# A change to a kernel

A Trainium2 kernel in raw Bass. Each change is traced through the code before it is run; then its result is given, and at the end why.

## The inputs

From the reference program:

~~~python
D_MODEL = 1024
BATCH = 1
SEQ = 1024
DEPTH = 1
DEC_BATCH = 1
DEC_SEQ = 64
PAST_LEN = 2048
CHUNK = 64
N_META = 16
EPS = 1e-6
D_POOL = D_MODEL // 2
POOL_WINDOWS = (2, 4, 8, 16)
N_POOL_GROUPS = len(POOL_WINDOWS)
POOL_GROUP_DIM = D_POOL // N_POOL_GROUPS
POOL_PAD = max(POOL_WINDOWS) - 1
GLA_HEADS = 4
GLA_DK = D_MODEL // 16
GLA_DV = D_MODEL // 8
D_QK = GLA_HEADS * GLA_DK
D_V = GLA_HEADS * GLA_DV
GATE_RANK = 16
GATE_TAU = 16.0
D_MIX = D_POOL + D_V
IN_SPLITS = (D_POOL, D_POOL + D_QK, D_POOL + 2 * D_QK, D_POOL + 2 * D_QK + D_V, D_POOL + 2 * D_QK + 2 * D_V)
D_IN = D_POOL + 2 * D_QK + 2 * D_V + GATE_RANK
N_GROUPS = 4
EXPERTS_PER_GROUP = 8
N_EXPERTS = N_GROUPS * EXPERTS_PER_GROUP
D_EXPERT = D_MODEL // 2
MOE_BLOCK = 128
kernel_name = 'hybrid_pool_gla_hiermoe_stream_step'
_drawn_inputs = setup_inputs
def setup_inputs(seed: int = 0) -> dict:
    key = jax.random.key(seed)
    ks = jax.random.split(key, 24)
    n = lambda i, shape: jax.random.normal(ks[i], shape, jnp.float32)
    return {
        'x_prompt': n(0, (BATCH, SEQ, D_MODEL)),
        'x_sample': n(1, (DEC_BATCH, DEC_SEQ, D_MODEL)),
        'state_pool': n(2, (DEPTH, DEC_BATCH, POOL_PAD, D_POOL)),
        'state_gla': n(3, (DEPTH, DEC_BATCH, GLA_HEADS, GLA_DK, GLA_DV)),
        'meta_tokens': n(4, (N_META, D_MODEL)),
        'norm_mix': 1.0 + 0.02 * n(5, (DEPTH, D_MODEL)),
        'w_in': n(6, (DEPTH, D_MODEL, D_IN)) * D_MODEL ** -0.5,
        'w_gate_up': n(7, (DEPTH, GATE_RANK, D_QK)) * GATE_RANK ** -0.5,
        'b_gate': 0.1 * n(8, (DEPTH, D_QK)),
        'w_pool': n(9, (DEPTH, N_POOL_GROUPS, POOL_GROUP_DIM, POOL_GROUP_DIM)) * POOL_GROUP_DIM ** -0.5,
        'pool_scale': 1.0 + 0.02 * n(10, (DEPTH, D_POOL)),
        'gla_norm': 1.0 + 0.02 * n(11, (DEPTH, D_V)),
        'w_out': n(12, (DEPTH, D_MIX, D_MODEL)) * D_MIX ** -0.5,
        'norm_ffn': 1.0 + 0.02 * n(13, (DEPTH, D_MODEL)),
        'w_router_group': n(14, (DEPTH, D_MODEL, N_GROUPS)) * D_MODEL ** -0.5,
        'b_router_group': 0.01 * n(15, (DEPTH, N_GROUPS)),
        'w_router_expert': n(16, (DEPTH, D_MODEL, N_EXPERTS)) * D_MODEL ** -0.5,
        'b_router_expert': 0.01 * n(17, (DEPTH, N_EXPERTS)),
        'w_expert_gate': n(18, (DEPTH, N_EXPERTS, D_MODEL, D_EXPERT)) * D_MODEL ** -0.5,
        'w_expert_up': n(19, (DEPTH, N_EXPERTS, D_MODEL, D_EXPERT)) * D_MODEL ** -0.5,
        'w_expert_down': n(20, (DEPTH, N_EXPERTS, D_EXPERT, D_MODEL)) * D_EXPERT ** -0.5,
        'norm_final': 1.0 + 0.02 * n(21, (D_MODEL,)),
    }
def setup_inputs(seed=0):
    import zlib
    import numpy as np
    out = dict(_drawn_inputs(seed))
    spreads = {}
    factors = {'gla_norm': 8.667,
     'b_router_group': 64.0,
     'b_router_expert': 5.051,
     'norm_final': 7.523,
     'pool_scale': 5.149,
     'norm_ffn': 2.994}
    for name, (base, spread) in spreads.items():
        noise = np.random.default_rng([zlib.crc32(name.encode()), seed]).standard_normal(out[name].shape)
        drawn = base * np.exp(spread * noise) if base else spread * noise
        out[name] = __import__('jax').numpy.asarray(drawn.astype(out[name].dtype))
    for name, factor in factors.items():
        out[name] = (out[name] * factor).astype(out[name].dtype)
    return out
~~~

## The kernel

This version passes the check below. Parts that the changes do not touch are left out, as marked.

~~~python
from contextlib import ExitStack
import concourse.bass as bass
from concourse import mybir
import numpy as np
F32 = mybir.dt.float32
BF16 = mybir.dt.bfloat16
I32 = mybir.dt.int32
ALU = mybir.AluOpType
ACT = mybir.ActivationFunctionType
AX = mybir.AxisListType
P = 128
D = 1024
KD = D // P
SEQ = 1024
SAMPLE = 64
CHUNK = 64
META = 16
PADS = CHUNK - META
TILES = (SAMPLE + PADS + META + SEQ) // P
EPS = 1e-6
D_POOL = D // 2
WINDOWS = (2, 4, 8, 16)
NG = len(WINDOWS)
HIST = max(WINDOWS) - 1
HEADS = 4
DK = D // 16
DV = D // 8
PAIRS = HEADS // 2
D_QK = HEADS * DK
D_V = HEADS * DV
RANK = 16
TAU = 16.0
D_IN = D_POOL + 2 * D_QK + 2 * D_V + RANK
U0, Q0, K0, V0, R0, Z0 = (0, D_POOL, D_POOL + D_QK, D_POOL + 2 * D_QK, D_POOL + 2 * D_QK + D_V, D_POOL + 2 * D_QK + 2 * D_V)
GROUPS = 4
PER_GROUP = 8
NE = GROUPS * PER_GROUP
FF = D // 2
KF = FF // P
NL = GROUPS + NE
BLOCK, STORE = 88, 96
TOKENS = SAMPLE + META + SEQ
PICKS = 2
EXTRA_PER_E = (TOKENS - 1) // BLOCK
EXTRA = (PICKS * TOKENS - 1) // BLOCK
PICK_ROWS = PICKS * TILES * P
EARLY_ROWS = PICK_ROWS - PICKS * P
OUT_ROWS = [SAMPLE] + [P] * (TILES - 1)
NO_ROW = 4096
QUEUES = 16
def gather_engine(slot):
    return 8 * (slot // 64) + slot // 4 % 8
def store_engine(slot):
    return slot * QUEUES // STORE
def slots_by_rank():
    load, free, order = [0] * QUEUES, list(range(BLOCK)), []
    while free:
        best = min(free, key=lambda j: (max(load[gather_engine(j)], load[store_engine(j)]), load[gather_engine(j)] + load[store_engine(j)], -j))
        load[gather_engine(best)] += 1
        load[store_engine(best)] += 1
        free.remove(best)
        order.append(best)
    return order
BIG = 3.0e38
SUMS_BUSY = 7
PE_TILES = {1: (0, 1), 3: (4, 5), 5: (6, 7), 7: (0, 1)}
PE_ORDER = sorted(PE_TILES)
DVE_ORDER = [i for i in range(TILES) if i not in PE_TILES]
START_BUSY, ROWS_BUSY = 54, 44
TG = 32
TG_AT = [(a, min(a + TG, BLOCK)) for a in range(0, BLOCK, TG)]
OWN = 3 * D // 8
REST = D // 4
REST_AT = [(6, 0), (7, 0), (6, REST)]
assert BLOCK <= STORE == P - TG == len(TG_AT) * TG and 2 * OWN + REST == D
_WIDTHS = [("ident", P), ("keep", PAIRS * P), ("causal", P), ("before", P), ("count_fix", NG * META),
           ("iota_block", STORE), ("iota_e", NE), ("first_g", GROUPS), ("first_e", PER_GROUP), ("pick", PICKS),
           ("valid", 1), ("block_edge", EXTRA_PER_E), ("iota_x", EXTRA), ("edge_x", EXTRA)]
COL = {}
# ... lines 80 to 83 left out
N_CONST = _at
def constants():
# ... lines 86 to 88 left out
    def put(name, v):
        c[:, COL[name][0]:COL[name][1]] = v
# ... lines 91 to 104 left out
    return c
def wait_parted(eng, sem, value, parted):
    eng.wait_ge(sem, value)
    if not isinstance(value, int):
        eng.sem_inc(parted, 1)
class Steps:
    def __init__(self, eng, sem):
        self.eng, self.sem, self.per, self.n, self.base = eng, sem, None, 0, 0
    def begin(self, i):
        self.n = 0
        self.base = i * self.per if self.per is not None else 0
    def __call__(self, ins):
        ins.then_inc(self.sem, 1)
        self.n += 1
    def settle(self):
        self.eng.wait_ge(self.sem, self.base + self.n)
    def then(self, ins):
        self(ins)
        self.settle()
    def end(self):
        assert self.per in (None, self.n)
        self.per = self.n
def build(nc, x_all, state_pool, state_gla, norm_mix, w_in, w_gate_up, b_gate, w_pool, pool_scale, gla_norm, w_out,
          norm_ffn, w_router, b_router, w_eg, w_eu, w_ed, norm_final, const,
          y_prompt, y_sample, pool_prompt, gla_prompt, pool_sample, gla_sample):
    hn_dram = nc.dram_tensor("hn_rows", (PICK_ROWS, D), F32, kind="Internal").ap()
    y_dram = nc.dram_tensor("pick_rows", (PICK_ROWS, D), F32, kind="Internal").ap()
    with ExitStack() as ctx:
        def sb(name, shape, dt=F32):
            return ctx.enter_context(nc.sbuf_tensor(name, shape, dt))
        def sem(name):
            return ctx.enter_context(nc.semaphore(name))
        bank = [ctx.enter_context(nc.psum_tensor(f"bank{n}", [P, 512], F32)) for n in range(8)]
        sc_bank, o_bank, kv_bank = (bank[5], bank[4]), (bank[4], bank[6]), (bank[3], bank[2])
        def o_of(r):
            return o_bank[r][:, 0:PAIRS * P].rearrange("p (a n) -> p a n", a=PAIRS)
        arena = sb("arena", [P, KD * D_IN + KD * D])
        w_in_sb = arena[:, 0:KD * D_IN].rearrange("p (k n) -> p k n", k=KD)
        w_out_sb = arena[:, KD * D_IN:KD * D_IN + KD * D].rearrange("p (k n) -> p k n", k=KD)
        EW = KD * FF
# ... lines 145 to 149 left out
        def con(name, rows=P):
            return cst[0:rows, COL[name][0]:COL[name][1]]
# ... lines 152 to 183 left out
        v_sb = kz_v[:, 2 * PAIRS * P:]
        sc = sb("sc", [P, HEADS, P])
# ... lines 186 to 212 left out
        M = sb("M", [P, PICKS, GROUPS, PER_GROUP])
        M_bf = sb("M_bf", [P, NE], BF16)
        M_tok = sb("M_tok", [P, PICKS, NE])
        R = sb("R", [P, NE])
# ... lines 217 to 227 left out
        NP = TILES * PICKS
        free_work = gate_work[:, :, :, :].rearrange("p s a n -> p (s a n)")
        at = [0, NP * NE, NP * NE + EXTRA * NE]
# ... lines 231 to 239 left out
        x_of = sb("x_of", [P, EXTRA])
        v_spare = kz_v[:, :]
        spare = window_work[:, :, :, :].rearrange("p s g n -> p (s g n)")
        lanes = [spare[:, 0:D], xs[:, :, :].rearrange("p k n -> p (k n)")]
        rows = [lanes[b][0:BLOCK, :] for b in range(2)]
        slotsT = [xnT[:, :, 0:STORE], hnT[:, :, 0:STORE]]
        rowsT = [xnT[:, :, 0:BLOCK], hnT[:, :, 0:BLOCK]]
        first_bank = (bank[0], bank[5])
        first_sel = gate_work[:, 0, 0, 0:BLOCK]
        sig = mixT[:, 0:3, :].rearrange("p k n -> p (k n)")
        gs = mixT[:, 3:6, :].rearrange("p k n -> p (k n)")
        hid = [osq[:, 0:3, :].rearrange("p k n -> p (k n)"), silu_r[:, 0:3, :].rearrange("p k n -> p (k n)")]
        ye = [v_spare[0:STORE, :], hs[0:STORE, :, :].rearrange("p k n -> p (k n)")]
        NH = KF * BLOCK
        assert NH <= 3 * P
        first_idx = sb("first_idx", [P, 1], I32)
        rows_idx = [sb(f"rows_idx{b}", [P, 1], I32) for b in range(2)]
        pick_idx = [sb(f"pick_idx{b}", [STORE, 1], I32) for b in range(2)]
        idx_xf = sb("idx_xf", [STORE, EXTRA])
        idx_xi = sb("idx_xi", [STORE, EXTRA], I32)
        x_lo = sb("x_lo", [P, EXTRA])
        x_hi = sb("x_hi", [P, EXTRA])
        x_at = sb("x_at", [P, 4])
        def lot(n):
            return arena[:, n * D:(n + 1) * D]
        y1 = [lot(2 * i) for i in range(TILES)]
        y2 = [lot(2 * i + 1) for i in range(TILES)]
        g_fin = lot(2 * TILES)
        fss = sb("fss", [P, TILES])
        fss_half = sb("fss_half", [P, len(PE_TILES)])
        diag = [lot(20)[:, n * P:(n + 1) * P] for n in range(PICKS * len(PE_TILES))]
        def half_row(h):
            return slice(h * D // 2, (h + 1) * D // 2)
        def outs_of(i):
            return i + 1 + len([n for n in PE_ORDER if n <= i])
        names = ("""ident_in consts_in gate_small_in state_small_in late_small_in xs_half_ready history_in x0_in x1_in x_rest_in w_z_in w_qk_in w_u_in w_r_in w_v_in
            w_out_in w_out_scaled hn_stored
            pe_xT pe_z pe_gate pe_qk pe_u pe_r pe_v pe_pool pe_kT pe_scores pe_kv pe_o pe_ones pe_wout pe_hT
            pe_router pe_rank pe_idx first_idx_ready first_sel_ready first_rows_zero pads_zero tile_out diag_ready pe_sums y_first_in lanes_skipped pe_half_out pe_own_T pe_first_rows pe_hist_T pe_small_T
            setup_dve setup_pool w_up_zero z_ready qk_ready ge_ready eb_ready enb_ready edec_ready u_ready er_ready v_ready kz_ready
            osq_ready rs_ready xs_ready hs_ready rexp_ready
            xnT_ready ga_ready cum_ready dec_ready qi_ready ki_ready kdec_ready sums_ready pooled_ready silu_ready
            mixp_ready mixo_ready h_added hnT_ready logits_ready routes_ready onehot_ready sc_ready sB_ready sA_ready idx_added
            u_kept own_added own_rstd_ready s_sample_ready pool_out_ready outs_stored idx_ready slots_ready
            parted dve_front dve_back dve_back_o dve_rank dve_once dve_moe dve_fin act_front act_back act_once act_fin history_kept pool_steps
            pe_eT rows_free pe_g pe_u2 pe_d sig_ready hid_ready eT_ready ye_ready row_idx_ready
            x_tab_dve x_tab_pe x_idx_ready x_w x_rows x_pe x_dve x_act x_stored x_pool pick_idx_ready
            fin_ready frstd_ready g_fin_in""").split()
        s = {n: sem(n) for n in names}
        g_in = [sem(f"g_in{b}") for b in range(2)]
        u_in = [sem(f"u_in{b}") for b in range(2)]
        d_in = [sem(f"d_in{b}") for b in range(2)]
        rows_in = [sem(f"rows_in{b}") for b in range(2)]
        ye_stored = [sem(f"ye_stored{b}") for b in range(2)]
        y_in = [sem(f"y_in{i}") for i in range(TILES)]
        w_in_v = w_in.rearrange("(p k) n -> p k n", k=KD)
        ZQ = 4
        ZC = P // ZQ
        GATE_SMALL, STATE_SMALL, LATE_SMALL = 1 + ZQ, 4, 7
        TABLE_STEPS = 10
        X_STEPS = 6
        YE_STEPS = 2 + len(TG_AT)
        block = ctx.enter_context(nc.Block())
        @block.sync
        def _(sp):
            x_tiles = x_all.rearrange("(t p) n -> p t n", p=P)
            sp.dma_start(h_all[:, 0, :], x_tiles[:, 0, :]).then_inc(s["x0_in"], 16)
            sp.dma_start(ident, const[:, COL["ident"][0]:COL["ident"][1]]).then_inc(s["ident_in"], 16)
            gate_small = [
                (b_gate_sb[:, :], b_gate.rearrange("(g p) -> p g", p=P)),
                *[(w_up_sb[q * ZC + ZC - RANK:(q + 1) * ZC, :], w_gate_up) for q in range(ZQ)],
            ]
            state_small = [
                (pool_in, state_pool),
                (sA[:, 0, :], state_gla[0:2].rearrange("h k v -> (h k) v")),
                (sA[:, 1, :], state_gla[2:4].rearrange("h k v -> (h k) v")),
                (w_pool_sb[:, :, :], w_pool.rearrange("g c d -> c g d")),
            ]
            late_small = [
                (mix_scale[:, 0:NG], pool_scale.rearrange("(g p) -> p g", p=P)),
                (mix_scale[:, NG:], gla_norm.rearrange("(g p) -> p g", p=P)),
                (g_ffn[:, :], norm_ffn.rearrange("(p k) -> p k", k=KD)),
                (w_r_sb[:, :, :], w_router.rearrange("(p k) n -> p k n", k=KD)),
                (b_r_sb[:, :], b_router.partition_broadcast(P)),
                (w_r_own[:, :, :], w_router.rearrange("(k p) n -> p k n", p=P)),
                (g_ffn_own[:, :], norm_ffn.rearrange("(k p) -> p k", p=P)),
            ]
            assert (len(gate_small), len(state_small), len(late_small)) == (GATE_SMALL, STATE_SMALL, LATE_SMALL)
            def load_w_in(name, a, b):
                sp.dma_start(w_in_sb[:, :, a:b], w_in_v[:, :, a:b]).then_inc(s[name], 16)
            with nc.allow_non_contiguous_dma("vectors of a few elements per partition"):
# ... lines 331 to 353 left out
            def load_weights(t, b):
# ... lines 355 to 359 left out
                if not isinstance(t, int):
                    sp.wait_ge(s["pe_u2"], 2 * (e - 1))
                sp.dma_start(wu[b], w_eu[bass.ds(e * D, D), :].rearrange("(p k) n -> p k n", k=KD)).then_inc(u_in[b], 16)
                if isinstance(t, int) and b == 1:
                    sp.wait_ge(rows_in[1], 16)
                if not isinstance(t, int):
                    sp.wait_ge(s["pe_d"], e - 1)
                sp.dma_start(wd[b], w_ed[bass.ds(e * FF, FF), :].rearrange("(k p) n -> p k n", p=P)).then_inc(d_in[b], 16)
            sp.wait_ge(s["pe_v"], TILES)
# ... lines 369 to 376 left out
            with sp.Fori(1, NE // 2) as t:
                for b in range(2):
                    sp.wait_ge(s["pe_g"], 2 * t + b - 1)
                    load_weights(t, b)
            sp.wait_ge(s["slots_ready"], 1)
            n_x = sp.value_load(steer[0:1, 0:1], min_val=0, max_val=EXTRA)
            sp.wait_ge(s["pe_d"], NE)
            with sp.If(n_x > 0):
                with sp.Fori(0, EXTRA) as n:
                    with sp.If(n < n_x):
# ... lines 387 to 389 left out
                        sp.dma_start(wd[0], w_ed[bass.ds(e * FF, FF), :].rearrange("(k p) n -> p k n", p=P)).then_inc(s["x_w"], 16)
                        wait_parted(sp, s["x_stored"], 16 * n + 16, s["parted"])
            sp.dma_start(g_fin, norm_final.partition_broadcast(P)).then_inc(s["g_fin_in"], 16)
            sp.wait_ge(s["pads_zero"], 16 * PICKS)
# ... lines 394 to 407 left out
        def _(pool):
            pool.memset(w_up_sb[:, :], 0.0).then_inc(s["w_up_zero"], 1)
            pool.memset(sc[:, :, :], 0.0).then_inc(s["setup_pool"], 1)
            pool.memset(sB[:, :, :], 0.0).then_inc(s["setup_pool"], 1)
            pool.memset(sum2[:, :, 0:1], 0.0).then_inc(s["setup_pool"], 1)
            pool.memset(idx_i[:, :], NO_ROW).then_inc(s["lanes_skipped"], 1)
            pool.memset(kz_v[:, PAIRS * P:2 * PAIRS * P], 0.0).then_inc(s["lanes_skipped"], 1)
            def windows(i, first=False):
                pool.wait_ge(s["u_ready"], i + 1)
                w = HIST + P
                g = s["pool_steps"]
                nc.gpsimd.tensor_tensor(sum2[:, :, 1:w], u_ext[:, :, 1:w], u_ext[:, :, 0:w - 1], ALU.add).then_inc(g, 1)
                pool.wait_ge(g, 3 * i + 1)
                nc.gpsimd.tensor_tensor(sum4[:, 1:, 3:w], sum2[:, 1:, 3:w], sum2[:, 1:, 1:w - 2], ALU.add).then_inc(g, 1)
                pool.wait_ge(g, 3 * i + 2)
                nc.gpsimd.tensor_tensor(sum2[:, 2:, 7:w], sum4[:, 2:, 7:w], sum4[:, 2:, 3:w - 4], ALU.add).then_inc(g, 1)
                pool.wait_ge(g, 3 * i + 3)
                nc.gpsimd.tensor_tensor(sum4[:, 3:, 15:w], sum2[:, 3:, 15:w], sum2[:, 3:, 7:w - 8], ALU.add).then_inc(s["sums_ready"], 1)
# ... lines 426 to 429 left out
            def gather(t, b):
# ... lines 431 to 437 left out
                else:
                    index = rows_idx[b][:, :]
                    nc.gpsimd.tensor_copy(index, idx_i[:, bass.ds(e, 1)]).then_inc(s["row_idx_ready"], 1)
                    wait_parted(pool, s["row_idx_ready"], e - 5, s["parted"])
                nc.gpsimd.indirect_dma_start(lanes[b], None, rows_of, bass.IndirectOffsetOnAxis(ap=index, axis=0),
                                             bounds_check=(EARLY_ROWS if isinstance(t, int) and e == 0 else PICK_ROWS) - 1, oob_is_err=False).then_inc(rows_in[b], 16)
            def scatter(t, b, first=False):
                e = 2 * t + b
                if not first:
                    wait_parted(pool, ye_stored[b], 16 * t, s["parted"])
                nc.gpsimd.tensor_copy(pick_idx[b][:, :], idx_i[0:STORE, bass.ds(e, 1)]).then_inc(s["pick_idx_ready"], 1)
                wait_parted(pool, s["pick_idx_ready"], e + 1, s["parted"])
                wait_parted(pool, s["ye_ready"], YE_STEPS * (e + 1), s["parted"])
                nc.gpsimd.indirect_dma_start(y_dram, bass.IndirectOffsetOnAxis(ap=pick_idx[b][:, :], axis=0), ye[b], None,
                                             bounds_check=PICK_ROWS - 1, oob_is_err=False).then_inc(ye_stored[b], 16)
# ... lines 453 to 462 left out
            gather(0, 1)
            pool.wait_ge(s["pe_eT"], 1)
            gather(1, 0)
            pool.wait_ge(s["rows_free"], 1)
            gather(1, 1)
            scatter(0, 0, first=True)
            pool.wait_ge(s["rows_free"], 2)
            gather(2, 0)
            scatter(0, 1, first=True)
            pool.wait_ge(s["rows_free"], 3)
            gather(2, 1)
            scatter(1, 0)
            with pool.Fori(3, NE // 2) as t:
                for b in range(2):
                    wait_parted(pool, s["rows_free"], 2 * t + b - 2, s["parted"])
                    gather(t, b)
                    scatter(t - 2 + b, 1 - b)
# ... lines 480 to 484 left out
            pool.wait_ge(s["x_idx_ready"], 1)
            pool.wait_ge(s["rows_free"], NE - 1)
            with pool.If(n_x > 0):
                with pool.Fori(0, EXTRA) as n:
                    with pool.If(n < n_x):
                        nc.gpsimd.tensor_copy(rows_idx[0][0:STORE, :], idx_xi[:, bass.ds(n, 1)]).then_inc(s["x_pool"], 1)
                        wait_parted(pool, s["x_pool"], n + 1, s["parted"])
                        nc.gpsimd.indirect_dma_start(lanes[0][0:STORE, :], None, hn_dram, bass.IndirectOffsetOnAxis(ap=rows_idx[0][0:STORE, :], axis=0),
                                                     bounds_check=PICK_ROWS - 1, oob_is_err=False).then_inc(s["x_rows"], 16)
                        wait_parted(pool, s["x_act"], (1 + YE_STEPS) * (n + 1), s["parted"])
                        nc.gpsimd.indirect_dma_start(y_dram, bass.IndirectOffsetOnAxis(ap=rows_idx[0][0:STORE, :], axis=0), ye[0], None,
                                                     bounds_check=PICK_ROWS - 1, oob_is_err=False).then_inc(s["x_stored"], 16)
                        wait_parted(pool, s["x_stored"], 16 * n + 16, s["parted"])
        @block.scalar
        def _(act):
            A = nc.scalar.activation
# ... lines 501 to 504 left out
            def rstd(steps, x, squares, out):
                steps.then(A(squares, x, ACT.Square, scale=D ** -0.5, accum_out=out))
                steps.then(A(out, out, ACT.Ln, bias=eps[:, 0:1]))
                steps(A(out, out, ACT.Exp, scale=-0.5))
                wait_parted(act, steps.sem, steps.base + steps.n, s["parted"])
            def x_scale(steps, i, first=False):
                x = h_all[:, bass.ds(i, 1), :]
                if not first:
                    wait_parted(act, s["pe_xT"], 2 * i, s["parted"])
                rstd(steps, x.rearrange("p a n -> p (a n)"), xs[:, :, :].rearrange("p k n -> p (k n)"), xss[:, 0:1])
                k = slice(0, KD // 2 if first else KD)
                A(xs[:, k, :], x.rearrange("t a (p k) -> t (a k) p", k=KD)[:, k, :], ACT.Copy, scale=xss[:, 0:1]).then_inc(s["xs_ready"], 1)
            def scale_w_out(a, b):
                for k in range(a, b):
                    A(w_out_sb[:, k, :], w_out_sb[:, k, :], ACT.Copy, scale=mix_scale[:, k:k + 1]).then_inc(s["w_out_scaled"], 1)
            def front_z(i, first=False):
                act.wait_ge(s["pe_z"], i + 1)
                if not first:
                    act.wait_ge(s["pe_gate"], i)
                A(z_sb[:, :], bank[3][:, 0:P], ACT.Copy).then_inc(s["z_ready"], 1)
# ... lines 525 to 537 left out
            def front_u(i, first=False):
                if not first:
                    act.wait_ge(s["pooled_ready"], i)
                    act.wait_ge(s["u_kept"], 1)
                    A(u_ext[:, :, 0:HIST], u_ext[:, :, P:P + HIST], ACT.Copy).then_inc(s["history_kept"], 1)
                    act.wait_ge(s["history_kept"], i)
                act.wait_ge(s["pe_u"], i + 1)
                A(u_ext[:, :, HIST:HIST + P], bank[4][:, :].rearrange("p (g n) -> p g n", g=NG), ACT.Copy).then_inc(s["u_ready"], 1)
            def front_r(i, first=False):
                act.wait_ge(s["pe_r"], i + 1)
                if not first:
                    act.wait_ge(s["mixo_ready"], i)
                A(er[:, :, :].rearrange("p h n -> p (h n)"), bank[5][:, :], ACT.Exp, scale=-1.0).then_inc(s["er_ready"], 1)
            def front_pool(i, first=False, mix=mixT):
                act.wait_ge(s["pe_pool"], i + 1)
                if not first and mix is mixT:
                    act.wait_ge(s["pe_wout"], i)
                A(mix[:, 0:NG, :].rearrange("p g n -> p (g n)"), bank[4][:, :], ACT.Copy).then_inc(s["mixp_ready"], 1)
            def front_end(i, first=False):
                act.wait_ge(s["pe_v"], i + 1)
                if not first:
                    act.wait_ge(s["pe_o"], i)
                A(v_sb[:, :], bank[6][:, :], ACT.Copy).then_inc(s["v_ready"], 1)
                act.wait_ge(s["pe_kT"], i + 1)
                A(kz[:, :], bank[2][:, 0:PAIRS * P], ACT.Copy).then_inc(s["kz_ready"], 1)
                act.wait_ge(s["pe_o"], i + 1)
                if not first:
                    act.wait_ge(s["pe_ones"], i)
                for r in range(2):
                    A(osq[:, r::2, :], o_of(r), ACT.Square).then_inc(s["osq_ready"], 1)
            def back_h(j, first=False):
                act.wait_ge(s["h_added"], j + 1)
                if not first:
                    act.wait_ge(s["pe_hT"], 2 * j)
                    wait_parted(act, s["hn_stored"], 16 * PICKS * j, s["parted"])
                h = h_all[:, bass.ds(j, 1), :]
                rstd(back, h.rearrange("p a n -> p (a n)"), hs[:, :, :].rearrange("p k n -> p (k n)"), hss[:, 0:1])
                A(hs[:, :, :], h.rearrange("t a (p k) -> t (a k) p", k=KD), ACT.Copy, scale=hss[:, 0:1]).then_inc(s["hs_ready"], 1)
                act.wait_ge(s["hs_ready"], j + 1)
                for k in range(PICKS):
                    act.dma_start(hn_dram[bass.ds(j * (PICKS * P) + k * P, P), :], hs[:, :, :].rearrange("p k n -> p (k n)")).then_inc(s["hn_stored"], 16)
            def back_o(j, steps=back):
                act.wait_ge(s["pe_ones"], j + 1)
                flat = rs[:, :, :].rearrange("p h n -> p (h n)")
                steps.then(A(flat, bank[5][:, :], ACT.Ln, bias=eps[:, 0:1]))
                A(flat, flat, ACT.Exp, scale=-0.5).then_inc(s["rs_ready"], 1)
            def back_router(j):
                act.wait_ge(s["logits_ready"], j + 1)
                A(eG[:, :], dG[:, :], ACT.Exp, accum_out=rt[:, 8:9]).then_inc(s["rexp_ready"], 1)
                A(rt[:, 9:10], rt[:, 7:8], ACT.Exp).then_inc(s["rexp_ready"], 1)
# ... lines 588 to 618 left out
            def own_squares(half):
                act.wait_ge(s["own_added"], half + 1)
                once(A(er[:, :, :].rearrange("p h n -> p (h n)"), h_all[:, TILES - 1, half * 512:(half + 1) * 512], ACT.Square, scale=D ** -0.5,
                       accum_out=ss_own[:, half:half + 1]))
                once.settle()
# ... lines 624 to 711 left out
        def _(dve):
            V = nc.vector
# ... lines 714 to 725 left out
            def x_turned(i, first=False):
                if not first:
                    dve.wait_ge(s["pe_v"], i)
                for half in range(2):
                    dve.wait_ge(s["pe_xT"], 2 * i + half + 1)
                    k = slice(half * KD // 2, (half + 1) * KD // 2)
                    V.tensor_tensor(xnT[:, k, :], bank[half][:, :].rearrange("p (k n) -> p k n", n=P),
                                    g_mix[:, k].unsqueeze(2).to_broadcast([P, KD // 2, P]), ALU.mult).then_inc(s["xnT_ready"], 1)
            def front_gates(i, first=False):
                dve.wait_ge(s["pe_gate"], i + 1)
                pre = bank[3][:, P:P + PAIRS * P].rearrange("p (a n) -> p a n", a=PAIRS)
                bias = b_gate_sb[:, :].unsqueeze(2).to_broadcast([P, PAIRS, P])
                front.then(V.tensor_tensor(gx[:, :, :], pre, bias, ALU.add))
                V.scalar_tensor_tensor(out=ga[:, :, :], in0=gx[:, :, :], scalar=-1.0, in1=gx[:, :, :], op0=ALU.mult, op1=ALU.max).then_inc(s["ga_ready"], 1)
# ... lines 740 to 776 left out
            def front_silu(i):
                dve.wait_ge(s["er_ready"], i + 1)
                flat = er[:, :, :].rearrange("p h n -> p (h n)")
                front.then(V.tensor_scalar(flat, flat, 1.0, None, ALU.add))
                front.then(V.reciprocal(flat, flat))
                V.tensor_tensor(silu_r[:, :, :].rearrange("p h n -> p (h n)"), bank[5][:, :], flat, ALU.mult).then_inc(s["silu_ready"], 1)
            def update(out, state, last_col, kv, signal):
                for p in range(PAIRS):
                    ins = V.scalar_tensor_tensor(out=out[:, p, :], in0=state[:, p, :], scalar=eb[:, p, last_col:last_col + 1],
                                                 in1=kv[:, p * DV:(p + 1) * DV], op0=ALU.mult, op1=ALU.add)
                    if p == PAIRS - 1:
                        ins.then_inc(signal, 1)
                    else:
                        front(ins)
# ... lines 791 to 806 left out
            def front_state(i, first=False):
                dve.wait_ge(s["pe_o"], i + 1)
                if not first:
                    dve.wait_ge(s["sB_ready"], i)
                    front.settle()
                update(sA, sB, P - 1, kv_bank[1], s["sA_ready"])
            def back_o(j, steps=back, mix=mixT):
                dve.wait_ge(s["rs_ready"], j + 1)
                flat = rs[:, :, :].rearrange("p h n -> p (h n)")
                steps.then(V.tensor_tensor(flat, flat, silu_r[:, :, :].rearrange("p h n -> p (h n)"), ALU.mult))
                steps(V.tensor_tensor(mix[:, NG::2, :], o_of(0), rs[:, 0::2, :], ALU.mult))
                V.tensor_tensor(mix[:, NG + 1::2, :], o_of(1), rs[:, 1::2, :], ALU.mult).then_inc(s["mixo_ready"], 1)
            def back_h(j):
                dve.wait_ge(s["pe_wout"], j + 1)
                h = h_all[:, bass.ds(j, 1), :].rearrange("p a n -> p (a n)")
                back(V.tensor_tensor(h[:, 0:512], bank[0][:, :], h[:, 0:512], ALU.add))
                V.tensor_tensor(h[:, 512:D], bank[1][:, :], h[:, 512:D], ALU.add).then_inc(s["h_added"], 1)
            def back_turned(j, first=False):
                if not first:
                    dve.wait_ge(s["pe_router"], j)
                for half in range(2):
                    dve.wait_ge(s["pe_hT"], 2 * j + half + 1)
                    k = slice(half * KD // 2, (half + 1) * KD // 2)
                    V.tensor_tensor(hnT[:, k, :], bank[half][:, :].rearrange("p (k n) -> p k n", n=P),
                                    g_ffn[:, k].unsqueeze(2).to_broadcast([P, KD // 2, P]), ALU.mult).then_inc(s["hnT_ready"], 1)
            def first_of(step, values, top, order, marks, out, valid=None):
                step.then(V.tensor_reduce(top, values, AX.X, ALU.max))
                step.then(V.scalar_tensor_tensor(out=marks, in0=values, scalar=top, in1=order, op0=ALU.is_ge, op1=ALU.mult))
                step.then(V.tensor_reduce(rt[:, 0:1], marks, AX.X, ALU.max))
                if valid is None:
                    step.then(V.tensor_scalar(out, marks, rt[:, 0:1], None, ALU.is_equal))
                else:
                    step.then(V.tensor_scalar(out, marks, rt[:, 0:1], valid, ALU.is_equal, ALU.mult))
            def own_added(half):
                dve.wait_ge(s["pe_half_out"], half + 1)
                h = h_all[:, TILES - 1, half * 512:(half + 1) * 512]
                V.tensor_tensor(h, bank[2 + half][:, :], h, ALU.add).then_inc(s["own_added"], 1)
            def own_turned(half):
                if half == 0:
                    dve.wait_ge(s["pe_router"], TILES - 1)
                dve.wait_ge(s["pe_own_T"], half + 1)
                k = slice(half * KD // 2, (half + 1) * KD // 2)
                V.tensor_tensor(hnT[:, k, :], bank[4 + half][:, :].rearrange("p (k n) -> p k n", n=P),
                                g_ffn_own[:, k].unsqueeze(2).to_broadcast([P, KD // 2, P]), ALU.mult).then_inc(s["hnT_ready"], 1)
# ... lines 851 to 880 left out
            def back_weights(j):
                dve.wait_ge(s["rexp_ready"], 2 * j + 2)
                rank.then(V.tensor_scalar(rt[:, 4:5], rt[:, 9:10], 1.0, rt[:, 8:9], ALU.add, ALU.mult))
                rank.then(V.reciprocal(rt[:, 5:6], rt[:, 4:5]))
                gates = gate_all[:, bass.ds(j, 1), :].rearrange("p a k -> p (a k)")
                rank(V.tensor_copy(gates[:, 0:1], rt[:, 5:6]))
                rank(V.tensor_tensor(gates[:, 1:2], rt[:, 5:6], rt[:, 9:10], ALU.mult))
# ... lines 888 to 919 left out
            def back_idx(j):
                dve.wait_ge(s["pe_idx"], j + 1)
                rank(V.tensor_scalar(token[:, :], token[:, :], float(PICKS * P), None, ALU.add))
                V.tensor_tensor(idx_f[0:STORE, :], idx_f[0:STORE, :], bank[7][0:STORE, 192:192 + NE], ALU.add).then_inc(s["idx_added"], 1)
# ... lines 924 to 956 left out
            V.tensor_copy(before_bf[:, :], con("before")).then_inc(s["setup_dve"], 1)
# ... lines 958 to 996 left out
            def first_rows_turned():
                for half in range(2):
                    if half == 0:
                        dve.wait_ge(s["pe_first_rows"], 1)
                    else:
                        dve.wait_ge(s["pe_eT"], 1)
                    k = slice(half * KD // 2, (half + 1) * KD // 2)
                    V.tensor_tensor(rowsT[0][:, k, :], first_bank[half][:, 0:4 * BLOCK].rearrange("p (k n) -> p k n", n=BLOCK),
                                    g_ffn[:, k].unsqueeze(2).to_broadcast([P, KD // 2, BLOCK]), ALU.mult).then_inc(s["eT_ready"], 1)
            def rows_turned(t, b):
                e = 2 * t + b
                dve.wait_ge(rows_in[b], 16 * t + 16)
                for a in range(0, STORE, TG):
                    by_k = lanes[b][a:a + TG, :].rearrange("t (k p) -> t k p", k=KD)
                    for q in range(0, P, TG):
                        ins = V.transpose(slotsT[b][q:q + TG, :, a:a + TG], by_k[:, :, q:q + TG])
                        if (a, q) == (STORE - TG, P - TG):
                            ins.then_inc(s["rows_free"], 1)
                        else:
                            moe(ins)
                dve.wait_ge(s["rows_free"], e)
                moe.settle()
                for half in range(2):
                    k = slice(half * KD // 2, (half + 1) * KD // 2)
                    V.tensor_tensor(rowsT[b][:, k, :], rowsT[b][:, k, :], g_ffn[:, k].unsqueeze(2).to_broadcast([P, KD // 2, BLOCK]),
                                    ALU.mult).then_inc(s["eT_ready"], 1)
            first_rows_turned()
            dve.wait_ge(s["pe_idx"], TILES)
# ... lines 1025 to 1030 left out
            def expert(t, b, last=False):
# ... lines 1032 to 1034 left out
                if not (first or last):
                    rows_turned(t + b, 1 - b)
                dve.wait_ge(s["sig_ready"], e + 1)
                moe.then(V.tensor_scalar(gs[:, 0:NH], sig[:, 0:NH], 1.0, None, ALU.add))
                moe.then(V.reciprocal(gs[:, 0:NH], gs[:, 0:NH]))
                moe.then(V.tensor_tensor(gs[:, 0:NH], bank[2 + b][:, 0:NH], gs[:, 0:NH], ALU.mult))
                for half in range(2):
                    dve.wait_ge(s["pe_u2"], 2 * e + half + 1)
                    part = slice(half * NH // 2, (half + 1) * NH // 2)
                    V.tensor_tensor(hid[b][:, part], bank[4 + half][:, 0:NH // 2], gs[:, part], ALU.mult).then_inc(s["hid_ready"], 1)
                if first:
                    rows_turned(0, 1)
                if not last:
                    moe.end()
                else:
                    dve.wait_ge(s["pe_d"], NE)
                    dve.wait_ge(ye_stored[b], 16 * t)
                    V.tensor_copy(ye[b][0:BLOCK, OWN:2 * OWN], bank[7][0:BLOCK, 0:OWN]).then_inc(s["ye_ready"], 1)
                    for (a, z), (n, c) in zip(TG_AT, REST_AT):
                        if n == 7:
                            V.tensor_copy(ye[b][a:z, 2 * OWN:D], bank[n][STORE:STORE + z - a, c:c + REST]).then_inc(s["ye_ready"], 1)
            expert(0, 0)
            expert(0, 1)
# ... lines 1058 to 1118 left out
            with dve.If(n_x > 0):
                with dve.Fori(0, EXTRA) as n:
                    with dve.If(n < n_x):
                        c = X_STEPS * n + TILES
                        st = [0]
                        def step(ins):
                            ins.then_inc(s["x_dve"], 1)
                            st[0] += 1
                            wait_parted(dve, s["x_dve"], c + st[0], s["parted"])
                        dve.wait_ge(s["x_pe"], 4 * n + 1)
                        for half in range(2):
# ... lines 1130 to 1139 left out
            def combine(i):
                if i == 0:
                    dve.wait_ge(s["y_first_in"], 16)
                else:
                    dve.wait_ge(y_in[i], 16 * PICKS)
                r = OUT_ROWS[i]
                final.then(V.scalar_tensor_tensor(out=y1[i][0:r, :], in0=y1[i][0:r, :], scalar=gate_all[0:r, i, 0:1], in1=h_all[0:r, i, :],
                                                  op0=ALU.mult, op1=ALU.add))
                if i == 0:
                    dve.wait_ge(y_in[0], 16)
                V.scalar_tensor_tensor(out=y1[i][0:r, :], in0=y2[i][0:r, :], scalar=gate_all[0:r, i, 1:2], in1=y1[i][0:r, :],
                                       op0=ALU.mult, op1=ALU.add).then_inc(s["fin_ready"], 1)
            def normalize(i):
                dve.wait_ge(s["frstd_ready"], i + 1)
                if i in PE_TILES:
                    for h, n in enumerate(PE_TILES[i]):
                        V.scalar_tensor_tensor(out=y2[i][:, half_row(h)], in0=bank[n][:, :], scalar=fss[:, i:i + 1], in1=g_fin[:, half_row(h)],
                                               op0=ALU.mult, op1=ALU.mult).then_inc(s["tile_out"], 1)
                    return
                r = OUT_ROWS[i]
                V.scalar_tensor_tensor(out=y2[i][0:r, :], in0=y1[i][0:r, :], scalar=fss[0:r, i:i + 1], in1=g_fin[0:r, :],
                                       op0=ALU.mult, op1=ALU.mult).then_inc(s["tile_out"], 1)
# ... lines 1162 to 1177 left out
        def _(pe):
            mm = nc.tensor.matmul
            def turn(out, src, n):
                return nc.tensor.transpose(out, src, ident[0:n, 0:n])
            def keep_busy(n):
                for _ in range(n):
                    mm(bank[3][:, 0:P], ones_bf[:, :], ones_bf[:, :], start=True, stop=True)
            def turn_x(i, first=False):
                pe.wait_ge(s["xs_ready"], i + 1)
                for half in range(2):
                    if first and half == 1:
                        pe.wait_ge(s["xs_half_ready"], 1)
                    for k in range(4):
                        last = turn(bank[half][:, k * P:(k + 1) * P], xs[:, 4 * half + k, :], P)
                    last.then_inc(s["pe_xT"], 1)
            def features(out, a, b):
                for k in range(KD):
                    last = mm(out, w_in_sb[:, k, a:b], xnT[:, k, :], start=k == 0, stop=k == KD - 1)
                return last
            def proj_z(i, first=False):
                if first:
                    pe.wait_ge(s["w_z_in"], 16)
                pe.wait_ge(s["xnT_ready"], 2 * i + 2)
                for n in range(KD // ZQ):
                    for q in range(ZQ):
                        k = q * (KD // ZQ) + n
                        last = mm(bank[3][q * ZC:(q + 1) * ZC, 0:P], w_in_sb[:, k, D_IN - ZC:D_IN], xnT[:, k, :],
                                  start=n == 0, stop=n == KD // ZQ - 1)
                last.then_inc(s["pe_z"], 1)
# ... lines 1207 to 1223 left out
            def proj_u(i, first=False):
                if first:
                    pe.wait_ge(s["w_u_in"], 16)
                else:
                    pe.wait_ge(s["mixo_ready"], i)
                for m in range(NG):
                    last = features(bank[4][:, m * P:(m + 1) * P], U0 + m * P, U0 + (m + 1) * P)
                last.then_inc(s["pe_u"], 1)
            def proj_r(i, first=False):
                if first:
                    pe.wait_ge(s["w_r_in"], 16)
                for m in range(HEADS):
                    last = features(bank[5][:, m * P:(m + 1) * P], R0 + m * P, R0 + (m + 1) * P)
                last.then_inc(s["pe_r"], 1)
            def proj_v(i, a, b, first=False):
                if first:
                    pe.wait_ge(s["w_v_in"], 16)
                for k in range(a, b):
                    last = mm(bank[6][:, :], xnT[:, k, :], w_in_sb[:, k, V0:R0], start=k == 0, stop=k == KD - 1)
                if b == KD:
                    last.then_inc(s["pe_v"], 1)
            def pool_mix(i):
                pe.wait_ge(s["pooled_ready"], i + 1)
                for g in range(NG):
                    last = mm(bank[4][:, g * P:(g + 1) * P], w_pool_sb[:, g, :], pooled[:, g, :], start=True, stop=True)
                last.then_inc(s["pe_pool"], 1)
            def turn_k(i):
                pe.wait_ge(s["kdec_ready"], i + 1)
                for p in range(PAIRS):
                    last = turn(bank[2][:, p * P:(p + 1) * P], k_dec[:, p, :], P)
                last.then_inc(s["pe_kT"], 1)
            def half(n):
                return slice(n * CHUNK, (n + 1) * CHUNK)
            def scores(i):
                pe.wait_ge(s["qi_ready"], i + 1)
                pe.wait_ge(s["ki_ready"], i + 1)
                pe.wait_ge(s["silu_ready"], i + 1)
                wait_parted(pe, s["mixp_ready"], i + 1, s["parted"])
                for p in range(PAIRS):
                    for c in range(2):
                        for r in range(2):
                            last = mm(sc_bank[r][half(c), p * CHUNK:(p + 1) * CHUNK], k_i[half(r), p, half(c)], q_i[half(r), p, half(c)],
                                      start=True, stop=True)
                last.then_inc(s["pe_scores"], 1)
            def chunk_products(i):
                pe.wait_ge(s["v_ready"], i + 1)
                wait_parted(pe, s["kz_ready"], i + 1, s["parted"])
                for p in range(PAIRS):
                    for r in range(2):
                        h = 2 * p + r
                        for c in range(2):
                            last = mm(kv_bank[c][half(r), p * DV:(p + 1) * DV], kz[half(c), h * DK:(h + 1) * DK], v_sb[half(c), h * DV:(h + 1) * DV],
                                      start=True, stop=True)
                last.then_inc(s["pe_kv"], 1)
            def outputs(i, first=False):
                pe.wait_ge(s["sc_ready"], 4 * i + 4)
                for p in range(PAIRS):
                    for r in range(2):
                        h = 2 * p + r
                        mm(o_of(r)[:, p, :], v_sb[:, h * DV:(h + 1) * DV], sc[:, h, :], start=p == 0, stop=False, skip_group_check=True)
                if first:
                    pe.wait_ge(s["setup_pool"], 2)
                    pe.wait_ge(s["s_sample_ready"], 1)
                else:
                    pe.wait_ge(s["sB_ready"], i)
                    wait_parted(pe, s["sA_ready"], i, s["parted"])
                for p in range(PAIRS):
                    for c, state in ((0, sA), (1, sB)):
                        for d in range(2):
                            for r in range(2):
                                last = mm(o_of(r)[half(d), p, half(c)], state[half(r), p, half(d)], q_i[half(r), p, half(c)],
                                          start=False, stop=True, skip_group_check=True)
                last.then_inc(s["pe_o"], 1)
            def head_means(j):
                pe.wait_ge(s["osq_ready"], 2 * j + 2)
                mm(bank[5][:, :], one_dv[:, :], osq[:, :, :].rearrange("p h n -> p (h n)"), start=True, stop=True).then_inc(s["pe_ones"], 1)
            def out_step(n, k, out, mix):
                return mm(out[:, :], mix[:, k, :], w_out_sb[:, k, n * 512:(n + 1) * 512], start=k == 0, stop=k == KD - 1)
            def project_out(j):
                pe.wait_ge(s["mixo_ready"], j + 1)
                pe.wait_ge(s["w_out_scaled"], KD)
                for n in range(2):
                    for k in range(KD):
                        done = out_step(n, k, bank[n], mixT)
                done.then_inc(s["pe_wout"], 1)
            def turn_own(half):
                pe.wait_ge(s["own_added"], half + 1)
                for k in range(4):
                    c = (4 * half + k) * P
                    last = turn(bank[4 + half][:, k * P:(k + 1) * P], h_all[:, TILES - 1, c:c + P], P)
                last.then_inc(s["pe_own_T"], 1)
            def router_own(half):
                pe.wait_ge(s["hnT_ready"], 2 * TILES - 1 + half)
                for k in range(half * KD // 2, (half + 1) * KD // 2):
                    for q in range(4):
                        own = slice(q * TG, (q + 1) * TG)
                        last = mm(bank[1][own, 0:NL], hnT[:, k, own], w_r_own[:, k, :], start=k == 0, stop=k == KD - 1)
                return last
            def turn_h(j):
                pe.wait_ge(s["hs_ready"], j + 1)
                for half in range(2):
                    for k in range(4):
                        last = turn(bank[half][:, k * P:(k + 1) * P], hs[:, 4 * half + k, :], P)
                    last.then_inc(s["pe_hT"], 1)
            def router(j):
                pe.wait_ge(s["hnT_ready"], 2 * j + 2)
                pe.wait_ge(s["idx_added"], j + 1)
                for k in range(KD):
                    for q in range(4):
                        own = slice(q * TG, (q + 1) * TG)
                        last = mm(bank[7][own, 0:NL], hnT[:, k, own], w_r_sb[:, k, :], start=k == 0, stop=k == KD - 1)
                last.then_inc(s["pe_router"], 1)
            def ranks(j):
                pe.wait_ge(s["routes_ready"], j + 1)
                mm(bank[7][:, 64:64 + NE], before_bf[:, :], M_bf[:, :], start=True, stop=True)
                mm(bank[7][:, 128:128 + NE], ones_bf[:, :], M_bf[:, :], start=True, stop=True).then_inc(s["pe_rank"], 1)
            def mark(j):
                pe.wait_ge(s["onehot_ready"], j + 1)
                for k in range(PICKS):
                    last = mm(bank[7][0:STORE, 192:192 + NE], at_rank[:, k, :], M_tok[:, k, :], start=k == 0, stop=k == PICKS - 1)
                last.then_inc(s["pe_idx"], 1)
            def turn_history():
                for g in range(NG):
                    last = turn(bank[7][:, g * HIST:(g + 1) * HIST], pool_in[:, g * P:(g + 1) * P], HIST)
                last.then_inc(s["pe_hist_T"], 1)
# ... lines 1349 to 1438 left out
            for half in range(2):
# ... lines 1440 to 1442 left out
                if half == 0:
                    last.then_inc(s["pe_first_rows"], 1)
            last.then_inc(s["pe_eT"], 1)
            mark(j)
            STRIPS = 2
            SW = P // STRIPS
            HALVES = (range(0, KF // 2), range(KF // 2, KF))
            def up(out, w, b, blocks=range(KF), first=False):
                for n, m in enumerate(blocks):
                    for k in range(KD):
                        if first and n == 0 and k == KD // 2:
                            pe.wait_ge(s["eT_ready"], 2)
                        for q in range(STRIPS):
                            last = mm(out[q * SW:(q + 1) * SW, n * BLOCK:(n + 1) * BLOCK], w[:, k, m * P + q * SW:m * P + (q + 1) * SW],
                                      rowsT[b][:, k, :], start=k == 0, stop=k == KD - 1)
                return last
            def down(b, hid_count=None):
                def tokens(k, g):
                    a, z = TG_AT[g]
                    return hid[b][:, k * BLOCK + a:k * BLOCK + z]
                def own(k, half):
                    for g, (a, z) in enumerate(TG_AT):
                        last = mm(bank[6 + half][a:z, 0:OWN], tokens(k, g), wd[b][:, k, half * OWN:(half + 1) * OWN],
                                  start=k == 0, stop=k == KF - 1)
                    return last
                def rest(k, g):
                    n, c = REST_AT[g]
                    a, z = TG_AT[g]
                    return mm(bank[n][STORE:STORE + z - a, c:c + REST], tokens(k, g), wd[b][:, k, 2 * OWN:D], start=k == 0 and c == 0,
                              stop=k == KF - 1, skip_group_check=True)
                for k in range(KF):
                    if hid_count is not None and k % 2 == 0:
                        pe.wait_ge(s["hid_ready"], hid_count + k // 2)
                    own(k, 0)
                    rest(k, 0)
# ... lines 1478 to 1481 left out
            def expert(t, b, last=False):
                e = 2 * t + b
                first = isinstance(e, int) and e == 0
                pe.wait_ge(s["eT_ready"], 1 if first else 2 * e + 2)
                pe.wait_ge(g_in[b], 16 * t + 16)
                up(bank[2 + b], wg[b], b, first=first).then_inc(s["pe_g"], 1)
                pe.wait_ge(u_in[b], 16 * t + 16)
                if first:
                    pe.wait_ge(s["pool_out_ready"], 2)
                for half in range(2):
                    up(bank[4 + half], wu[b], b, HALVES[half]).then_inc(s["pe_u2"], 1)
                pe.wait_ge(d_in[b], 16 * t + 16)
                if not (isinstance(t, int) and e == 0):
                    pe.wait_ge(s["ye_ready"], YE_STEPS * e)
                down(b, 2 * e + 1).then_inc(s["pe_d"], 1)
            expert(0, 0)
            expert(0, 1)
# ... lines 1499 to 1504 left out
            n_x = pe.value_load(steer[0:1, 0:1], min_val=0, max_val=EXTRA)
            pe.wait_ge(s["ye_ready"], YE_STEPS * NE)
            with pe.If(n_x > 0):
                with pe.Fori(0, NP) as n:
                    pe.wait_ge(s["x_tab_dve"], TABLE_STEPS * n + TABLE_STEPS - 1)
                    mm(bank[7][0:STORE, 0:EXTRA], at_rank[:, 0, :], x_hi[:, :], start=True, stop=True).then_inc(s["x_tab_pe"], 1)
                pe.nop()
            with pe.If(n_x > 0):
# ... lines 1513 to 1529 left out
            for n, i in enumerate(PE_ORDER):
# ... lines 1531 to 1533 left out
                for h, m in enumerate(PE_TILES[i]):
                    mm(bank[m][:, :], ident, h_all[:, i, half_row(h)], start=True, stop=False)
                    mm(bank[m][:, :], diag[PICKS * n], y1[i][:, half_row(h)], start=False, stop=False)
                    mm(bank[m][:, :], diag[PICKS * n + 1], y2[i][:, half_row(h)], start=False, stop=True).then_inc(s["pe_sums"], 1)
def kernel(**inputs):
    import concourse.bacc as bacc
# ... lines 1540 to 1565 left out
    for name, v in data.items():
        v = np.ascontiguousarray(v)
        arrays[f"in_{name}"] = v
        args.append(nc.dram_tensor(f"in_{name}", v.shape, F32, kind="ExternalInput").ap())
# ... lines 1570 to 1572 left out
    for name, shape, _ in outs:
        args.append(nc.dram_tensor(f"out_{name}", shape, F32, kind="ExternalOutput").ap())
# ... lines 1575 to 1578 left out
~~~

## The check

Each version is built for the chip and then run in the instruction-level simulator with its race detector on. The run must end, and the outputs must be finite and agree with the reference within bounds. A version can fail by a data race, a semaphore race, a deadlock, NaN or inf, wrong values, a read of memory that it has not written, or a refusal by the build. The simulator fills memory that was never written with NaN and refuses most reads of bytes that still belong to an earlier tile.

## Change 1, to the kernel above

~~~diff
--- before.py
+++ after.py
@@ -1276,11 +1276,14 @@
                                       start=True, stop=True)
                 last.then_inc(s["pe_kv"], 1)
             def outputs(i, first=False):
-                pe.wait_ge(s["sc_ready"], 4 * i + 4)
+                wait_parted(pe, s["sc_ready"], 4 * i + 4, s["parted"])
                 for p in range(PAIRS):
-                    for r in range(2):
-                        h = 2 * p + r
-                        mm(o_of(r)[:, p, :], v_sb[:, h * DV:(h + 1) * DV], sc[:, h, :], start=p == 0, stop=False, skip_group_check=True)
+                    for turn_about in range(2):
+                        for r in range(2):
+                            h, c = 2 * p + r, turn_about ^ r
+                            for d in range(2):
+                                mm(o_of(r)[half(d), p, half(c)], v_sb[half(c), h * DV + d * DV // 2:h * DV + (d + 1) * DV // 2], sc[half(c), h, half(c)],
+                                   start=p == 0 and turn_about == 0, stop=False, skip_group_check=True)
                 if first:
                     pe.wait_ge(s["setup_pool"], 2)
                     pe.wait_ge(s["s_sample_ready"], 1)
~~~

### Trace

1. Hunk by hunk.
   - Hunk line 1: in `outputs`, the wait on `sc_ready` for `4 * i + 4` becomes `wait_parted`, which adds an increment of `parted` on the PE queue when `i` is a register.
   - Hunk line 2: each full matmul (K=128, M=128, N=128) per `(p, r)` becomes four with K=64, M=64, N=64, over chunk `c` and DV half `d`. It touches `o_of(r)` in bank 4 (r=0) and bank 6 (r=1), `v_sb` and `sc`. `start` becomes `p == 0 and turn_about == 0`.

2. The wait. `wait_parted` does `eng.wait_ge(sem, value)` and then, for a non-int value, `eng.sem_inc(parted, 1)`. At i=0 the value is the int 4, so nothing is added. In a loop it is `4*i+4`, the same threshold as before. Could the new increment of `parted` satisfy some wait wrongly? Every printed use passes `s["parted"]` only as the target of an increment, and no printed line waits on it. The wait still stands before every matmul of the block, so ordering is no weaker.

3. Coverage. With `c = turn_about ^ r`:
   - turn_about 0: r=0 takes c=0, r=1 takes c=1.
   - turn_about 1: r=0 takes c=1, r=1 takes c=0.

   For each p, all of (r, c, d) occurs once, 16 matmuls over both p. Bank columns are p*128 + 64c to +64, partitions 64d to +64, so columns 0..255 on all 128 partitions of each bank are written.

4. Slices. `h * DV + d * DV // 2` evaluates `d*128//2`: for h=3, d=1 it gives 448 to 512. The weight slice is [64, 64] and `sc[half(c), h, half(c)]` is [64, 64], and the output is [64, 64]. Both inputs start at partition 64c and the output at 64d, giving array positions (64c, 64d). `chunk_products` prints operands of the same start partitions, and the tensor engine page of the Trainium skill derives the tile from them. The operands are legal.

5. Is the value the same? The old product summed all 128 key tokens, including the off-diagonal blocks of `sc`. `pool.memset(sc[:, :, :], 0.0)` zeroes them, and `scores` only makes `k_i[..., half(c)]` against `q_i[..., half(c)]`. The copy from score bank to `sc` is in left-out lines; the four increments per tile fit two r and two c. Cross-chunk influence comes through `sA` and `sB` in the second loop. Dropping zero terms leaves the sums unchanged.

6. Written bits. For bank 4, p=0, turn 0: d=0 with start clears quadrants 0-1, d=1 with start clears quadrants 2-3. Does the second start erase the first's bits? The Trainium skill's PSUM page limits the clear to the quadrants written, so it does not. Turn 1 (columns 64..127) and p=1 (columns 128..255) have start False on clear bits and overwrite. Bank 6 starts with c=1 and behaves alike. The state matmuls then find every bit set and add. No stale score or value data from banks 4 and 6 survives.

7. Row tiles. The PSUM page warns that different row tiles writing one bank × quadrant together collide. Sequence, as (row, bank), each twice for d: (0,4), (64,6), (64,4), (0,6), (0,4), (64,6), (64,4), (0,6). Can (0,4) overlap (64,4)? The latter needs array tiles (64, 64d), occupied by the (64,6) pair issued after (0,4). Matmuls start and end in program order, so the end of (64,6) implies the end of (0,4). For (0,6) then (0,4) then (64,6): (0,4) d=1 starts only after (0,6) d=1 leaves its tile, and (64,6) starts after that. The order holds on that basis.

8. Seam to the state loop. It begins (0,4) d=0, then (64,6) d=0. The first needs tile (0,0), used by (0,6) d=0, which ends after (64,4). The second may meet (0,6) d=1 only in quadrants 2-3 while writing quadrants 0-1, and the warning is for one bank × quadrant. At d=1, (0,4) needs tile (0,64), freed by (0,6) d=1, before (64,6) d=1.

9. Readers before and after. The old contents of bank 6 are read under `v_ready`, waited in `chunk_products`; bank 4's scores under `sc_ready`, and its pool output under `mixp_ready`. Later readers await `pe_o` on the last matmul, which ends last. `v_sb` and `sc` are read in subsets of the former regions, so their writers' waits still suffice.

10. Weighing. No wrong index, missing bit or lost wait appears. The riskiest new access is the pair of row tiles writing one `o_of(r)` bank; `c = turn_about ^ r`, which puts the other bank between them, closes it, with some residue if the detector judges row tiles more strictly. The forecast is a pass.

Verdict before the run: it passes the check (chance of passing: 84 in 100).

### Result

The version failed with a data race.

~~~text
PsumBankConflict: PSUM bank conflict (core 0): PE WRITE(bank4) and the earlier PE WRITE(bank4) both use PSUM bank 4, partitions 0-31, and nothing orders them: the earlier instruction is PE instruction #211 and engine PE is only synchronized with PE instructions through #202. PSUM collision: two Tensor Engine matmuls from different row tiles (stationary operands at SBUF partitions 0 and 64, tiling mode 64x64) write the same PSUM bank quadrant (partitions 0-63 and 0-63) without ordering. The PE array runs different row tiles of one tiling mode concurrently; on trn2 this is NRT error 1004 (PSUM_COLLISION) at 4 or more fp32 columns per matmul and silently wrong sums at 1-2 columns.
Prior Instruction I-2558 :  PE Matmult wait:S[sc_ready]>=4 out=[dt.float32@bank4_set:[[512, 64], [1, 64]]] in=[dt.float32@sc_set:[[512, 64], [1, 64]], dt.float32@kz_v_set+512:[[1024, 64], [1, 64]]] start_tensor_calc=True stop_tensor_calc=False tile_size=(64, 64) tile_position=(0, 0) 
Current Instruction I-2562 :  PE Matmult out=[dt.float32@bank4_set+64:[[512, 64], [1, 64]]] in=[dt.float32@sc_set+32832:[[512, 64], [1, 64]], dt.float32@kz_v_set+66048:[[1024, 64], [1, 64]]] start_tensor_calc=False stop_tensor_calc=False tile_size=(64, 64) tile_position=(64, 0) 
~~~

## Trying a fix

The message names two PE writes of `bank4`, partitions 0-31. I-2558 is p=0, turn 0, r=0, c=0, d=0 at tile (0, 0); I-2562, four matmuls later, is turn 1, r=0, c=1, d=0 at tile (64, 0). PE is synchronized only through #202, before #211. The added `c = turn_about ^ r` makes each `o_of(r)` bank change row tile. The bank 6 pair between them is no wait, so step 7's in-order argument supplies no ordering. The same slip recurs between the p passes, in bank 6, and at the state loop, whose row tile is r. A repair needs a wait on completion or an explicit drain at every row change that is left within a bank. Taking c=1-r for both pairs first, then c=r, leaves one change per bank, covered by one semaphore, and matches the state loop. `scores` and `chunk_products` keep one row tile per bank.

~~~diff
--- before.py
+++ after.py
@@ -278,5 +278,5 @@
             pe_router pe_rank pe_idx first_idx_ready first_sel_ready first_rows_zero pads_zero tile_out diag_ready pe_sums y_first_in lanes_skipped pe_half_out pe_own_T pe_first_rows pe_hist_T pe_small_T
             setup_dve setup_pool w_up_zero z_ready qk_ready ge_ready eb_ready enb_ready edec_ready u_ready er_ready v_ready kz_ready
-            osq_ready rs_ready xs_ready hs_ready rexp_ready
+            osq_ready rs_ready xs_ready hs_ready rexp_ready pe_o_turn
             xnT_ready ga_ready cum_ready dec_ready qi_ready ki_ready kdec_ready sums_ready pooled_ready silu_ready
             mixp_ready mixo_ready h_added hnT_ready logits_ready routes_ready onehot_ready sc_ready sB_ready sA_ready idx_added
@@ -1278,11 +1278,15 @@
             def outputs(i, first=False):
                 wait_parted(pe, s["sc_ready"], 4 * i + 4, s["parted"])
-                for p in range(PAIRS):
-                    for turn_about in range(2):
+                for turn_about in range(2):
+                    if turn_about == 1:
+                        wait_parted(pe, s["pe_o_turn"], i + 1, s["parted"])
+                    for p in range(PAIRS):
                         for r in range(2):
-                            h, c = 2 * p + r, turn_about ^ r
+                            h, c = 2 * p + r, 1 - (turn_about ^ r)
                             for d in range(2):
-                                mm(o_of(r)[half(d), p, half(c)], v_sb[half(c), h * DV + d * DV // 2:h * DV + (d + 1) * DV // 2], sc[half(c), h, half(c)],
-                                   start=p == 0 and turn_about == 0, stop=False, skip_group_check=True)
+                                last = mm(o_of(r)[half(d), p, half(c)], v_sb[half(c), h * DV + d * DV // 2:h * DV + (d + 1) * DV // 2], sc[half(c), h, half(c)],
+                                          start=p == 0 and turn_about == 0, stop=False, skip_group_check=True)
+                    if turn_about == 0:
+                        last.then_inc(s["pe_o_turn"], 1)
                 if first:
                     pe.wait_ge(s["setup_pool"], 2)
~~~

Turn 0 writes bank 4 from row 64 and bank 6 from row 0; its eighth matmul increments `pe_o_turn`, and turn 1 waits for i + 1 before the rows swap. The state loop then keeps turn 1's rows. The p=0 starts still precede every other column write. New risks are one more semaphore, about 155 by the printed names, and the register wait in the loop, which follows the existing `wait_parted` form. A left-out caller or a hidden later fault is the remainder. Chance of passing: 88 in 100.

The patched version passed the check.

The passing run confirms that the wait on `pe_o_turn`, with both pairs regrouped, satisfies the detector, though the patched version was not run on a chip. The patch cures the fault: rows change once per bank, behind a completion count. All 64x64 products stay. Given up is any overlap between the two turns. No run tested the state-loop seam or the move of `turn_about` outside `p` alone.

## Why change 1 failed

The deciding rule, from the Trainium skill's PSUM page, is that different row tiles may not write one bank and quadrant at the same time, and that software must order them. Disjoint columns do not help.

In the original, the first products were full 128-row matmuls and the row-tiled state matmuls already kept one row tile per bank.

A chip is exposed too: the skill reports error 1004 at 4 or more columns, and these have 64. This pair was not run there.

The trace in hindsight. Step 7 reached the right hazard and closed it wrongly. "Matmuls start and end in program order, so the end of (64,6) implies the end of (0,4)" is sound, but the step also assumed that (64,4) cannot start until (64,6) has ended. The tensor engine page of the Trainium skill says the drain of one matmul overlaps the fill of the next, so reusing an array tile is no completion fence.

The printed loop has no increment or wait between turns, which showed the gap before the run.

Step 8 repeats the assumption at the seam: the last (64,4) with d=0 and the first state matmul (0,4) share quadrants 0-1. By the same rule that is a further conflict; the run stopped before it. The patched version removes it by ending on rows `half(r)`.

Step 10 therefore called the risk closed by interleaving banks. Steps 3 to 6, on coverage, slices, zero blocks and written bits, stand.

To carry over. Whenever matmuls use different row tiles, as when a full-array matmul is split along the contraction, list the row tile of each write per PSUM bank and quadrant. Where it changes within one tiling mode, require an explicit drain or a wait, direct or through another engine's increment, that rests on a completion increment carried by the last earlier write there or by a matmul issued after it; an intervening matmul of the same tiling mode on another bank, with no wait, orders nothing.
